# Two-layer trunk: gated state-space scan, dilated attention, then causal attention

A Trainium2 kernel in Tile, and a series of changes to it. Each change is traced through the code, then its result is given.

`trunk_kernel` records every operation in a `Plan`, which collects the operation's predecessors and tiles; `order` then places the operations per engine and gives tiles their slots, and `emit` issues them in that order under `tc.manual_schedule()`. Weight tiles arrive by DMA in `raw`, are split into `whi` and `wlo`, and each projection sums three products in PSUM. PSUM is eight one-bank tiles: three under the tag "acc" and five under "x". In each attention step `scores` writes the two heads of a pair to different PSUM tiles from operands at partitions 0 and 64, and VectorE and ScalarE turn them into unnormalised probabilities in "p" tiles. A slot returns to its tag's free list only when the tile's last counted user has been placed.

## The inputs

The reference program's inputs, by name, type and shape:

~~~text
x: float32 [1, 256, 1024]
even_norm_w: float32 [1, 1024]
even_w_in: float32 [1, 1024, 8208]
even_conv_w: float32 [1, 2048, 4]
even_conv_b: float32 [1, 2048]
even_dt_bias: float32 [1, 16]
even_a_log: float32 [1, 16]
even_d_skip: float32 [1, 16]
even_ssd_norm_w: float32 [1, 1024]
even_q_norm: float32 [1, 64]
even_k_norm: float32 [1, 64]
even_w_out: float32 [1, 1536, 1024]
odd_norm_w: float32 [1, 1024]
odd_w_in: float32 [1, 1024, 4096]
odd_q_norm: float32 [1, 64]
odd_k_norm: float32 [1, 64]
odd_w_out: float32 [1, 1024, 1024]
~~~

## The kernel

This version passes the check below. Parts that the changes do not touch are left out, as marked.

~~~python
import heapq
from collections import deque
from contextlib import ExitStack, contextmanager
import numpy as np
import concourse.bass as bass
import concourse.tile as tile
from concourse import mybir
from concourse._compat import with_exitstack
F32 = mybir.dt.float32
F32R = mybir.dt.float32r
AF = mybir.ActivationFunctionType
ALU = mybir.AluOpType
AX = mybir.AxisListType
PSUM = bass.MemoryType.PSUM
DRAM = bass.MemoryType.DRAM
D = 1024
S = 256
P = 128
NT = 2
KD = D // P
EPS = 1e-6
NSH = 16
NEV = 8208
Z0, XS0, B0, C0, DT0, Q0, K0, V0, G0 = 0, 1024, 2048, 2560, 3072, 3088, 4624, 6160, 7696
M_G0, M_G1, M_G2, M_CB, TRI, IDN, ROPE = 0, 384, 512, 640, 1024, 1280, 1408
NCONST = ROPE + 4 * 32
R_SSD, R_CB, R_QK, R_CW, R_DTB = 0, 8, 24, 28, 92
NROWS = 93
NWARM = 11
FIRST = 3
PAIRS = 2
NK2, NP384, NRAW, NW, AHEAD = 15, 18, 3, 3, 2
ORDER0 = "q2 v0 k01_0 B C xs1 xs0 z1 dt q01_0 z0 v1 k2 k01_1 v2 q01_1 g".split()
ORDER1 = "q0 k0 v0 g0 q1 k1 v1 g1".split()
PARTS0, PARTS1 = ((0, 8), (8, 4)), ((0, 4), (4, 4))
def weight_tiles():
    def tok(w, cols, k0=0, nk=KD):
        return [(w, k0 + h, 4, 512, cols) for h in range(0, nk, 4)]
    def fm(w, c, n=512):
        return [(w, 0, 8, 256, [(c + h, 256)]) for h in range(0, n, 256)]
    i0, i1, o0, o1 = "even_w_in", "odd_w_in", "even_w_out", "odd_w_out"
    out = lambda w, parts: [t for k0, n in parts for c in range(2) for t in tok(w, [(512 * c, 512)], k0, n)]
    l0 = {"B": fm(i0, B0), "C": fm(i0, C0), "g": fm(i0, G0), "dt": []}
    for h in range(2):
        l0[f"xs{h}"], l0[f"z{h}"] = fm(i0, XS0 + 512 * h), fm(i0, Z0 + 512 * h)
    for n, b in (("q", Q0), ("k", K0)):
        l0[f"{n}2"] = tok(i0, [(b + 1024, 512)])
        for h in range(2):
            l0[f"{n}01_{h}"] = tok(i0, [(b + 256 * h, 256), (b + 512 + 256 * h, 256)])
    for g in range(3):
        l0[f"v{g}"] = tok(i0, [(V0 + 512 * g, 512)])
    l1 = {f"{n}{c}": tok(i1, [(1024 * j + 512 * c, 512)]) for j, n in enumerate("qkv") for c in range(2)}
    l1 |= {f"g{c}": fm(i1, 3072 + 512 * c) for c in range(2)}
    return ([t for n in ORDER0 for t in l0[n]] + out(o0, PARTS0) + [t for n in ORDER1 for t in l1[n]] + out(o1, PARTS1))
def laid_out(arrays):
    out = np.empty((len(weight_tiles()), P, 2048), np.float32)
    for i, (name, k0, nk, _, cols) in enumerate(weight_tiles()):
        w = np.asarray(arrays[name])[0, P * k0:P * (k0 + nk)]
        w = np.concatenate([w[:, c:c + n] for c, n in cols], axis=1)
        out[i] = w.reshape(nk, P, -1).transpose(1, 0, 2).reshape(P, 2048)
    return out
class View:
    def __init__(self, tile_, ap):
        self.tile, self.ap = tile_, ap
    def _on(self, ap):
        return View(self.tile, ap)
    @property
    def shape(self):
        return self.ap.shape
    def __getitem__(self, key):
        return self._on(self.ap[key])
    def rearrange(self, s, **k):
        return self._on(self.ap.rearrange(s, **k))
    def bitcast(self, dt):
        return self._on(self.ap.bitcast(dt))
    def unsqueeze(self, a):
        return self._on(self.ap.unsqueeze(a))
    def to_broadcast(self, shape):
        return self._on(self.ap.to_broadcast(shape))
    def pattern(self, offset, ap):
        return self._on(bass.AP(self.ap.tensor, self.ap.offset + offset, ap))
    def region(self):
        t = self.tile
        if t.whole:
            return slice(0, 1), np.zeros(1, np.int64)
        (pitch, np_), free = self.ap.ap[0], self.ap.ap[1:]
        p0, e0 = divmod(self.ap.offset, t.pitch)
        idx = np.array([e0])
        for st, n in free:
            if st:
                idx = (idx[:, None] + st * np.arange(n)[None, :]).ravel()
        return slice(p0 // 32, (p0 + np_ - 1) // 32 + 1), idx
    def place(self):
        ap = self.ap
        if self.tile.tag.name == "scratch":
            return ap
        return bass.AP(self.tile.buffer(ap.dtype), ap.offset, ap.ap)
class LogicalTile:
    def __init__(self, tag, whole):
        self.tag, self.whole = tag, whole
        self.pitch = tag.pitch
        n = 1 if whole else self.pitch
        self.last = np.full((1 if whole else 4, n), -1, np.int64)
        self.readers = []
        self.seq = len(tag.tiles)
        tag.tiles.append(self)
        self.users = 0
        self.end = 0.0
        self.slot = None
    def buffer(self, dt):
        return self.tag.buffer(self.slot, dt)
class Tag:
    def __init__(self, name, bufs):
        self.name, self.bufs, self.tiles = name, bufs, []
        self.next = 0
        self.free = [(0.0, i) for i in range(len(bufs))]
        self.views = {}
        self.pitch = bufs[0].shape[-1] if len(bufs[0].shape) == 2 else None
    def buffer(self, i, dt):
        if (i, dt) not in self.views:
            b = self.bufs[i]
            self.views[i, dt] = (b if b.dtype == dt else b.bitcast(dt)).tensor
        return self.views[i, dt]
class Op:
    __slots__ = ("engine", "method", "args", "kw", "preds", "succs", "tiles", "cost", "done", "prio", "left",
                 "ready", "start", "end", "seq", "lanes", "shape", "group")
class Recorder:
    def __init__(self, plan, name):
        self._plan, self._name = plan, name
    def __getattr__(self, method):
        return lambda *args, **kw: self._plan.record(self._name, method, args, kw)
def free_size(ap):
    n = 1
    for d in ap.shape[1:]:
        n *= d
    return n
class Plan:
    ENGINES = ("pe", "act", "dve", "pool", "sp")
    DMA_RATE = 330.0
    DMA_LATENCY = 2500.0
    LATENCY = {"pe": 110.0, "act": 60.0, "dve": 60.0, "pool": 110.0, "sp": 80.0}
    GAP = 12.0
    SWITCH = 150.0
    HOLD = 0.0
    def __init__(self, nc, sbuf, psum):
        self.nc, self.sbuf, self.psum = nc, sbuf, psum
        self.ops, self.tags, self.groups = [], {}, []
        self.delay, self.earliest = 0, 0.0
        for e in self.ENGINES:
            setattr(self, e, Recorder(self, e))
    def tag(self, name, bufs, n, dt, space):
        if name not in self.tags:
            pool = {"sb": self.sbuf, "ps": self.psum}[space]
            self.tags[name] = Tag(name, [pool.tile([128, n], dt, name=f"{name}_{i}") for i in range(bufs)])
        return self.tags[name]
    def tile(self, shape, name, bufs=1, n=None, dt=F32, space="sb"):
        size = 1
        for d in shape[1:]:
            size *= d
        tag = self.tag(name, bufs, n or size, dt, space)
        t = LogicalTile(tag, space == "ps")
        v = View(t, tag.bufs[0][:shape[0], :size])
        if len(shape) == 3:
            v = v.rearrange("p (a b) -> p a b", a=shape[1])
        elif len(shape) == 4:
            v = v.rearrange("p (a b c) -> p a b c", a=shape[1], b=shape[2])
        return v
    def scratch(self, ap):
        tag = Tag("scratch", [ap])
        return View(LogicalTile(tag, True), ap)
    @contextmanager
    def group(self):
        first = len(self.ops)
        yield
        self.groups.append([op.seq for op in self.ops[first:] if op.engine == "pe"])
    @contextmanager
    def later(self, n):
        self.delay += n
        yield
        self.delay -= n
    @contextmanager
    def not_before(self, ns):
        self.earliest = ns
        yield
        self.earliest = 0.0
    def record(self, engine, method, args, kw):
        op = Op()
        op.engine, op.method, op.args, op.kw = engine, method, args, kw
        op.seq = len(self.ops)
        op.prio = op.seq + self.delay
        op.ready = self.earliest
        op.group = None
        outs = [args[0]] + ([kw["accum_out"]] if kw.get("accum_out") is not None else [])
        if method == "tensor_tensor_reduce":
            outs.append(args[7])
        ins = [a for a in list(args[1:]) + [v for k, v in kw.items() if k != "accum_out"]
               if isinstance(a, View) and not any(a is o for o in outs)]
        preds, tiles = set(), []
        for v in ins:
            self.touch(op, v, False, preds, tiles)
        for v in outs:
            if isinstance(v, View):
                self.touch(op, v, True, preds, tiles)
        preds.discard(-1)
        preds.discard(op.seq)
        op.preds, op.tiles, op.succs = preds, tiles, []
        for t in tiles:
            t.users += 1
        op.cost, op.done = self.price(op, outs, ins)
        self.ops.append(op)
    def touch(self, op, v, write, preds, tiles):
        t = v.tile
# ... lines 213 to 282 left out
    def order(self):
# ... lines 284 to 300 left out
        for op in ops:
            if not op.left:
                heapq.heappush(waiting[op.engine], (op.ready, op.seq))
        todo, now, order = len(ops), 0.0, []
        while todo:
            moved = False
            for e in self.ENGINES:
# ... lines 308 to 347 left out
                elif e == "sp":
                    size = max(a.ap.nbytes() if isinstance(a, View) else a.nbytes() for a in op.args)
                    dma = max(dma, now + 1300.0) + max(size / self.DMA_RATE, 60.0)
                    op.end = dma + self.DMA_LATENCY - 1300.0
                else:
                    op.end = now + op.done
                order.append(op)
                for t in op.tiles:
                    t.users -= 1
                    t.end = max(t.end, op.end)
                    if not t.users and t.slot is not None:
                        t.tag.free.append((t.end + self.LATENCY[e], t.slot))
                for s in op.succs:
                    n = ops[s]
                    n.left -= 1
                    if n.engine == op.engine == "pe":
                        n.ready = max(n.ready, op.start)
                    else:
                        n.ready = max(n.ready, op.end + self.LATENCY[n.engine])
                    if not n.left:
                        heapq.heappush(waiting[n.engine], (n.ready, s))
            if moved:
                continue
            nxt = [free[e] for e in self.ENGINES if avail[e] and free[e] > now]
            nxt += [waiting[e][0][0] for e in self.ENGINES if waiting[e] and waiting[e][0][0] > now]
            for tag in self.tags.values():
                nxt += [f[0] for f in tag.free if f[0] > now]
            nxt += [max(waiting[e][0][0], free[e]) for e in self.ENGINES if waiting[e] and free[e] > now]
            if not nxt:
                blocked = [min(avail[e]) for e in self.ENGINES if avail[e]]
                raise RuntimeError(f"no buffer for {[(ops[b[1]].engine, ops[b[1]].method, [t.tag.name for t in ops[b[1]].tiles]) for b in blocked]}")
            now = min(nxt)
        self.total = max(op.end for op in ops)
        return order
    def choose(self, avail, run, shape, now):
# ... lines 383 to 421 left out
    def take(self, tiles):
        for t in sorted({t for t in tiles if t.slot is None}, key=lambda t: t.seq):
            if t.tag.name == "scratch":
                continue
            f = min(t.tag.free)
            t.tag.free.remove(f)
            t.slot = f[1]
    def emit(self, tc):
        order = self.order()
        eng = {"pe": self.nc.tensor, "act": self.nc.scalar, "dve": self.nc.vector, "pool": self.nc.gpsimd,
               "sp": self.nc.sync}
        real = lambda a: a.place() if isinstance(a, View) else a
        with tc.manual_schedule():
            for op in order:
                getattr(eng[op.engine], op.method)(*[real(a) for a in op.args],
                                                   **{k: real(v) for k, v in op.kw.items()})
def host_constants():
    c = np.zeros((P, NCONST), np.float32)
    p = np.arange(P)[:, None]
    j = np.arange(S)[None, :]
    def blocks(valid):
        lo = valid(p, j[:, :P])
        hi = valid(p + P, j)
        return np.concatenate([lo, hi], axis=1)
# ... lines 446 to 470 left out
def trunk_kernel(ctx: ExitStack, tc: tile.TileContext, x, tiles_host, dtw_host, norms, xt_host, params, bparams, consts, causal_mask, out):
    nc = tc.nc
    pool = ctx.enter_context(tc.tile_pool(name="sb", bufs=1))
    dram = ctx.enter_context(tc.tile_pool(name="dr", bufs=1, space=DRAM))
    psum = ctx.enter_context(tc.tile_pool(name="ps", bufs=1, space=PSUM))
    plan = Plan(nc, pool, psum)
    pe, act, dve, gps, sp = plan.pe, plan.act, plan.dve, plan.pool, plan.sp
    count = [0]
    def sb(shape, dt=F32, tag=None, bufs=1, name=None):
        count[0] += 1
        return plan.tile(shape, tag or f"{name}_{count[0]}", bufs, dt=dt)
    def k2():
        return sb([P, 512], tag="k2", bufs=NK2)
    def p384():
        return sb([P, 384], tag="p", bufs=NP384)
    def pst(tag, shape=(P, 512)):
        tag, bufs = ("acc", 3) if tag == "acc" else ("x", 5)
        return plan.tile(shape, tag, bufs, n=512, space="ps")
    heads8 = lambda v: v.rearrange("p (h e) -> p h e", h=8)
    two = lambda v: v.rearrange("p (f s) -> p f s", f=2)
    flat = lambda v: v.rearrange("p a b -> p (a b)")
    specs, wq, wpos = weight_tiles(), [], [0]
    def load_split(between=()):
        i = len(wq)
        _, _, nk, n, _ = specs[i]
        between = list(between)
        raw = sb([P, nk, n], tag="raw", bufs=NRAW)
        pieces = (512, 512, 1024) if i == 0 else (1024, 1024)
        c = 0
        for size in pieces:
            sl = slice(c, c + size)
            c += size
            sp.dma_start(flat(raw)[:, sl], tiles_host[i, :, sl])
            if between:
                between.pop(0)()
        hi = sb([P, nk, n], F32R, tag="whi", bufs=NW)
        lo = sb([P, nk, n], F32R, tag="wlo", bufs=NW)
        k = 0
        for size in pieces:
            sl = slice(k, k + size // n)
            k += size // n
            act.copy(hi[:, sl, :], raw[:, sl, :])
            dve.tensor_tensor(lo[:, sl, :], raw[:, sl, :], hi[:, sl, :].bitcast(F32), ALU.subtract)
        wq.append((hi, lo))
    def weights():
        i = wpos[0]
        wpos[0] += 1
        while len(wq) < min(i + AHEAD + 1, len(specs)):
            load_split()
        return wq[i]
    xv = x[0].rearrange("(t p) d -> p t d", p=P)
    xt = {}
    xh = sb([P, KD, S], F32R, name="xh")
    xl = sb([P, KD, S], F32R, name="xl")
    cst = sb([P, NCONST], name="cst")
    ident = cst[:, IDN:IDN + P]
# ... lines 527 to 529 left out
    def load_x(t):
        for h in range(2):
            xt[t, h] = k2()
            sp.dma_start(xt[t, h], xv[:, t, 512 * h:512 * h + 512])
    def rstd_pow(dst, src, scale, eps=None):
        gps.tensor_scalar(dst, src, scale, EPS if eps is None else eps, ALU.mult, ALU.add)
        gps.tensor_tensor(dst, dst, nhalf[:, :src.shape[-1]], ALU.pow)
    class Rows:
        def __init__(self, of):
            self.of, self.r, self.eps = of, [None] * NT, [None] * NT
    ncol = sb([P, 2 * KD], name="ncol")
    all1 = sb([P, P], name="all1")
    def rms(t, rows):
        ssq = sb([P, 2], tag="ssqx", bufs=2)
        for h in range(2):
            act.activation(k2(), xt[t, h], AF.Square, accum_out=ssq[:, h:h + 1])
        r = sb([P, 3], tag="rx", bufs=4)
        dve.tensor_tensor(r[:, 0:1], ssq[:, 0:1], ssq[:, 1:2], ALU.add)
        rstd_pow(r[:, 1:2], r[:, 0:1], 1.0 / D)
        dve.tensor_scalar(r[:, 2:3], r[:, 0:1], EPS / D, EPS * EPS, ALU.mult, ALU.add)
        rows.r[t], rows.eps[t] = r[:, 1:2], r[:, 2:3]
    def along_tokens(cols):
        n = len(cols)
        d = sb([P, 512], tag="k2", bufs=NK2)
        for i, c in enumerate(cols):
            dve.tensor_scalar(d[:, P * i:P * i + P], ident, c, None, ALU.mult)
        rp = pst("s")
        pe.matmul(rp[:, :P * n], all1, d[:, :P * n], start=True, stop=True)
        return rp
    def split_scaled(hi, lo, src, col):
        act.activation(hi, src, AF.Copy, scale=col)
        dve.scalar_tensor_tensor(lo, src, col, hi.bitcast(F32), ALU.mult, ALU.subtract)
    def enter(t, h, layer):
        tp = pst("t", (P, 4, P))
        for i in range(4):
            pe.transpose(tp[:, i, :], xt[t, h][:, P * i:P * i + P], ident)
        for i in range(4):
            k, ts_ = 4 * h + i, slice(P * t, P * t + P)
            split_scaled(xh[:, k, ts_], xl[:, k, ts_], tp[:, i, :], ncol[:, KD * layer + k:KD * layer + k + 1])
    def mm3(acc, a, b, first, last):
        pe.matmul(acc, a[0], b[0], start=first, stop=False)
        pe.matmul(acc, a[0], b[1], start=False, stop=False)
        pe.matmul(acc, a[1], b[0], start=False, stop=last)
    blocks = lambda v: v.rearrange("p (i b) -> p b i", b=2)
    def proj_tok(rows_of, t_first=False, perm=False):
        accs = [pst("acc") for _ in range(NT)]
        w = {}
        order = [(i, t) for i in range(2) for t in range(NT)]
# ... lines 578 to 590 left out
    def proj_fm():
        acc = pst("acc", (P, 2, S))
        wh, wl = weights()
        for f in range(2):
            fs = slice(P * f, P * f + P)
            for k in range(KD):
                first, last = k == 0, k == KD - 1
                pe.matmul(acc[:, f, :], wh[:, k, fs], xh[:, k, :], start=first, stop=False)
                pe.matmul(acc[:, f, :], wh[:, k, fs], xl[:, k, :], start=False, stop=False)
                pe.matmul(acc[:, f, :], wl[:, k, fs], xh[:, k, :], start=False, stop=last)
        return acc
    def silu_fm(scale=None):
        acc = proj_fm()
        if scale is not None:
            a = two(k2())
            dve.tensor_tensor(a, acc, scale.unsqueeze(1).to_broadcast([P, 2, S]), ALU.mult)
            acc = a
        th = two(k2())
        act.activation(th, acc, AF.Tanh, scale=0.5)
        g = two(k2())
        dve.scalar_tensor_tensor(g, th, 1.0, acc, ALU.add, ALU.mult)
        return g
    def split(src):
        hi, lo = (sb([P, S], F32R, tag="mix", bufs=24) for _ in range(2))
        act.copy(hi, src)
        dve.tensor_tensor(lo, src, hi.bitcast(F32), ALU.subtract)
        return hi, lo
    def out_proj(mix, parts, finish, by_column=(), halves=False):
        accs, half_accs, nk = {}, [], len(mix)
        for k0, n in parts:
            w = {}
            last = k0 + n == nk
            def run(t, c, k, cols=slice(0, 512)):
                h, l = mix[k]
                ts_ = slice(P * t, P * t + P)
                wh, wl = w[c, (k - k0) // 4]
                kk = (k - k0) % 4
                mm3(accs[t, c], (h[:, ts_], l[:, ts_]), (wh[:, kk, cols], wl[:, kk, cols]), k == 0, k == nk - 1)
            def run_halves(k, hf):
                accs[NT - 1, 1] = half_accs[hf]
                run(NT - 1, 1, k, slice(256 * hf, 256 * hf + 256))
# ... lines 632 to 663 left out
    def settle():
        for item in list(posts):
            name, deps, fn = item
            if item in posts and deps <= done:
                posts.remove(item)
                fn()
                done.add(name)
                settle()
    def run_steps(steps, order, after=lambda i: None):
        for i, n in enumerate(order):
            fn = steps[n]
            fn()
            done.add(n)
            after(i)
            settle()
        assert not posts
# ... lines 680 to 715 left out
    def dt_path():
# ... lines 717 to 763 left out
        cd = plan.scratch(dram.tile([16, S], F32, name="cd", tag="cd"))
# ... lines 765 to 782 left out
    def conv_step(name, i):
        def fn():
            state[name] = conv_block(i) + conv_block(i + 1)
        return fn
    def cb():
        cbm = []
        for g in range(4):
            Bg, Cg = state["B"][g], state["C"][g]
            cp = pst("s")
            pe.matmul(cp[:, 0:256], Bg[:, 0:P], Cg[:, 0:S], start=True, stop=True)
            pe.matmul(cp[:, 256:384], Bg[:, P:S], Cg[:, P:S], start=True, stop=True)
            m = p384()
            dve.tensor_tensor(m, cp[:, :384], cst[:, M_CB:M_CB + 384], ALU.mult)
            cbm.append(m)
        state["cbm"] = cbm
    def xs_tok(hf):
        def fn():
            xs, dt = state[f"xs{hf}"], state["dt"]
            out = []
            for t in range(NT):
                tp = pst("t")
                for b in range(4):
                    pe.transpose(tp[:, P * b:P * b + P], xs[b][:, P * t:P * t + P], ident)
                xd = heads8(k2())
                dve.tensor_tensor(xd, heads8(tp), dt[:, t, 8 * hf:8 * hf + 8].unsqueeze(2).to_broadcast([P, 8, 64]),
                                  ALU.mult)
                out.append(xd)
            state[f"xdt{hf}"] = out
        return fn
    def z_step(hf):
        def fn():
            state[f"z{hf}"] = [silu_fm() for _ in range(2)]
        return fn
    def ssd(hf):
        def fn():
            xs, xdt, gates, ncs, cd = (state[n] for n in (f"xs{hf}", f"xdt{hf}", f"z{hf}", "ncs", "cd"))
            ysq = sb([P, NT, 2], name=f"ysq{hf}")
            sqs, ys = [], []
            for gg in range(2):
                g = 2 * hf + gg
                csb = sb([P, 4, S], tag="qkT", bufs=4)
                sp.dma_start(csb, cd.pattern(4 * g * S, [[0, P], [S, 4], [1, S]]))
                ms = []
                for h in range(4 * g, 4 * g + 4):
                    m = p384()
                    for sl, st in ((slice(0, 256), 0), (slice(256, 384), 1)):
                        dve.tensor_scalar(m[:, sl], csb[:, h % 4, P * st:], ncs[:, st, h:h + 1], 0.0, ALU.add, ALU.min)
                    act.activation(m, m, AF.Exp)
                    dve.tensor_tensor(m, m, state["cbm"][g], ALU.mult)
                    ms.append(m)
                yp = two(pst("s"))
                with plan.group():
                    for i in range(2):
                        for st, (c0, n, l0) in enumerate(((0, 256, 0), (256, 128, 128))):
                            for j in range(2):
                                pe.matmul(yp[64 * j:64 * j + 64, i, l0:l0 + n], xdt[st][:, 4 * gg + 2 * i + j, :],
                                          ms[2 * i + j][:, c0:c0 + n], start=st == 0, stop=st == 1)
                for i in range(2):
                    bb = 2 * gg + i
                    b = 4 * hf + bb
                    y = xs[bb][:, :S]
                    dve.scalar_tensor_tensor(y, y, dcol[:, b:b + 1], yp[:, i, :], ALU.mult, ALU.add)
                    dve.tensor_tensor(y, y, gates[bb // 2][:, bb % 2, :], ALU.mult)
                    sq = p384()[:, :S]
                    act.activation(sq, y, AF.Square)
                    sqs.append(sq)
                    ys.append(y)
                dve.tensor_tensor(sq, sqs[bb - 1], sq, ALU.add)
                qp = pst("o")
                for t in range(NT):
                    pe.matmul(qp[:, t:t + 1], sq[:, P * t:P * t + P], ones, start=True, stop=True)
                dve.tensor_copy(ysq[:, :, gg], qp[:, 0:2])
            rstd_pow(flat(ysq), flat(ysq), 1.0 / (256 * 16))
            ybc = two(along_tokens([ysq[:, t, gg:gg + 1] for gg in range(2) for t in range(NT)]))
            for bb in range(4):
                b = 4 * hf + bb
                y = ys[bb]
                dve.scalar_tensor_tensor(y, y, nw4[:, b:b + 1], ybc[:, bb // 2, :], ALU.mult, ALU.mult)
                state["mix", b] = split(y)
        return fn
    def qk_chunk(kind, rows, t_first=False, norm=slice(0, 0)):
        accs = proj_tok(rows, t_first)
        T = sb([P, 4, S], tag="qkT", bufs=4)
        tab, rs = rope[kind], []
        for t in range(NT):
            acc = accs[t]
            raw = heads8(k2())
            act.copy(flat(raw), acc)
            sq = heads8(k2())
            act.activation(flat(sq), acc, AF.Square)
            r = sb([P, 8], tag="rq", bufs=12)
            dve.tensor_reduce(r, sq, AX.X, ALU.add)
            rstd_pow(r, r, 1.0 / 64, rows.eps[t])
            rs.append(r)
            h = slice(0, 8) if kind % 2 else norm
            n = h.stop - h.start
            if n:
                dve.tensor_tensor(raw[:, h, :], raw[:, h, :], r[:, h].unsqueeze(2).to_broadcast([P, n, 64]), ALU.mult)
            t1 = sb([P, 8, 16], tag="t1", bufs=2)
            t2 = sb([P, 8, 16], tag="t2", bufs=2)
            dve.tensor_tensor(t1, raw[:, :, 0:16], tab[:, 0, t, :].unsqueeze(1).to_broadcast([P, 8, 16]), ALU.mult)
            pitch = raw.ap.ap[0][0]
            swapped = raw.pattern(8, [[pitch, P], [64, 8], [-8, 2], [1, 8]])
            dve.tensor_tensor(t2.rearrange("p h (i e) -> p h i e", i=2), swapped,
                              tab[:, 1, t, :].rearrange("p (i e) -> p i e", i=2).unsqueeze(1).to_broadcast([P, 8, 2, 8]),
                              ALU.mult)
            dve.tensor_tensor(raw[:, :, 0:16], t1, t2, ALU.add)
            tp = pst("t", (P, 4, P))
            for i in range(4):
                pe.transpose(tp[:, i, :], flat(raw)[:, P * i:P * i + P], ident)
            act.activation(T[:, :, P * t:P * t + P], tp, AF.Copy, scale=qkcol[:, kind:kind + 1])
        return T, rs
    TILES = ((0, slice(0, 128)), (1, slice(128, 384)))
    BLOCKS = ((0, slice(0, 128)), (1, slice(128, 256)))
    def scores(todo):
        banks, room = [], 0
        for *_, dilated in todo:
            size = 256 if dilated else 384
            if room < size:
                pair, room = [pst("s") for _ in range(2)], 512
            banks.append([v[:, 512 - room:512 - room + size] for v in pair])
            room -= size
        out = [[p384() for _ in range(2)] for _ in todo]
        with plan.group():
            for ((qT, _), (kT, _), j, _, _, dilated), sps in zip(todo, banks):
                for t, sl in BLOCKS if dilated else TILES:
                    for i in range(2):
                        a, b = (v[64 * i:64 * i + 64, j // 2, :] for v in (qT, kT))
                        if dilated:
                            pe.matmul(sps[i][:, sl], blocks(a)[:, t], blocks(b)[:, t], start=True, stop=True)
                        else:
                            pe.matmul(sps[i][:, sl], a[:, P * t:P * t + P], b[:, 0:P * t + P], start=True, stop=True)
        for ((_, qr), _, j, mask, stats, dilated), sps, pts in zip(todo, banks, out):
            for i in range(2):
                for t, sl in BLOCKS if dilated else TILES:
                    mn, den = stats[i][t]
                    dve.tensor_tensor_reduce(pts[i][:, sl], sps[i][:, sl], mask[:, 0:128] if dilated else mask[:, sl],
                                             1.0 if dilated else qr[t][:, j + i:j + i + 1], 3e38, ALU.add, ALU.min, mn)
                    act.activation(pts[i][:, sl], pts[i][:, sl], AF.Exp, bias=mn, scale=-1.0, accum_out=den)
        return out
    def p_transposed(pt, c, dilated=False):
        n = 2 if dilated else 3
        for t, sl in BLOCKS if dilated else TILES:
            dve.tensor_scalar(pt[:, sl], pt[:, sl], c[t], 0.5, ALU.mult, ALU.mult)
        tp = pst("t")
        for i in range(n):
            pe.transpose(tp[:, P * i:P * i + P], pt[:, P * i:P * i + P], ident)
        pT = p384()
        act.copy(pT[:, :P * n], tp[:, :P * n])
        return pT
    def pv(op, pTs, vs, first, last, dilated=False):
        for kt, (c0, n, l0) in enumerate(((0, 128, 0), (128, 128, 0)) if dilated else ((0, 256, 0), (256, 128, 128))):
            for j in range(2):
                o = op[64 * j:64 * j + 64, :]
                o = blocks(o)[:, kt] if dilated else o[:, l0:l0 + n]
                pe.matmul(o, vs[j][kt], pTs[j][:, c0:c0 + n], start=first and kt == 0, stop=last and kt == 1)
    def v_chunk(rows, perm=False):
        accs = proj_tok(rows, perm=perm)
        vt = []
        for t in range(NT):
            v = heads8(k2())
            if rows.r[t] is None:
                act.copy(flat(v), accs[t])
            else:
                act.activation(flat(v), accs[t], AF.Copy, scale=rows.r[t])
            vt.append(v)
        return vt
    def gate_out(op, g2):
        o = p384()[:, :S]
        dve.tensor_tensor(o, op, g2, ALU.mult)
        return split(o)
    masks = {0: cst[:, M_G0:M_G0 + 384]}
    masks[1], masks[2] = (cst[:, m:m + 128] for m in (M_G1, M_G2))
    pts, s0, sd, coef = {}, {}, {}, {}
    for hf in range(2):
        s0[hf] = sb([P, NT, 8], name=f"s0{hf}")
        sd[hf] = [sb([P, 2, 8], name=f"s{g}{hf}") for g in (1, 2)]
    def slot_scores(g, pr, q, k, j):
        hf, c = pr // 2, 2 * (pr % 2)
        st = s0[hf] if g == 0 else sd[hf][g - 1]
        views = [[(st[:, t, c + i:c + i + 1], st[:, t, 4 + c + i:5 + c + i]) for t in range(2)] for i in range(2)]
        return q, k, j, masks[g], views, g > 0
    def merge(hf):
        def fn():
            tok = plan.scratch(dram.tile([S, 8], F32, name=f"tok{hf}", tag=f"tok{hf}"))
            blk = plan.scratch(dram.tile([S, 8], F32, name=f"blk{hf}", tag=f"blk{hf}"))
            mine = sb([P, 2, 8], name=f"mine{hf}")
            theirs = {"tok": sb([P, NT, 8], name=f"in_tok{hf}"), "blk": sb([P, 2, 8], name=f"in_blk{hf}")}
            sp.dma_start(tok.pattern(0, [[8, P], [8 * P, NT], [1, 8]]), s0[hf])
            sp.dma_start(theirs["blk"], tok.pattern(0, [[16, P], [8, 2], [1, 8]]))
            a, b = sd[hf]
            dve.tensor_tensor(mine[:, :, 0:4], a[:, :, 0:4], b[:, :, 0:4], ALU.min)
            e = [sb([P, 2, 4], name=f"e{g}{hf}") for g in range(2)]
            t = sb([P, 2, 4], name=f"t{hf}")
            for g in range(2):
                dve.tensor_tensor(e[g], mine[:, :, 0:4], sd[hf][g][:, :, 0:4], ALU.subtract)
                act.activation(e[g], e[g], AF.Exp)
            dve.tensor_tensor(mine[:, :, 4:8], e[0], a[:, :, 4:8], ALU.mult)
            dve.tensor_tensor(t, e[1], b[:, :, 4:8], ALU.mult)
            dve.tensor_tensor(mine[:, :, 4:8], mine[:, :, 4:8], t, ALU.add)
            sp.dma_start(blk.pattern(0, [[16, P], [8, 2], [1, 8]]), mine)
            sp.dma_start(theirs["tok"], blk.pattern(0, [[8, P], [8 * P, NT], [1, 8]]))
            for side, own in (("tok", s0[hf]), ("blk", mine)):
                ot = theirs[side]
                m, eo, et, z = (sb([P, 2, 4], name=f"{n}{side}{hf}") for n in ("m", "eo", "et", "z"))
                dve.tensor_tensor(m, own[:, :, 0:4], ot[:, :, 0:4], ALU.min)
                for x_, y_ in ((eo, own), (et, ot)):
                    dve.tensor_tensor(x_, m, y_[:, :, 0:4], ALU.subtract)
                    act.activation(x_, x_, AF.Exp)
                dve.tensor_tensor(z, eo, own[:, :, 4:8], ALU.mult)
                dve.tensor_tensor(et, et, ot[:, :, 4:8], ALU.mult)
                dve.tensor_tensor(z, z, et, ALU.add)
                dve.reciprocal(z, z)
                dve.tensor_tensor(eo, eo, z, ALU.mult)
                if side == "tok":
                    coef[0, hf] = eo
                else:
                    for g in range(2):
                        dve.tensor_tensor(e[g], e[g], eo, ALU.mult)
                        coef[g + 1, hf] = e[g]
        return fn
    def dil_pair(pr):
        def fn():
            op = pst("o")
            todo = []
            for g in range(3):
                cf, c = coef[g, pr // 2], 2 * (pr % 2)
                pTs = [p_transposed(pts[g, pr][j], [cf[:, t, c + j:c + j + 1] for t in range(2)], g > 0)
                       for j in range(2)]
                vs = [[state[f"v{g}"][t][:, 2 * pr + j, :] for t in range(NT)] for j in range(2)]
                todo.append((pTs, vs, g == 0, g == 2, g > 0))
            with plan.group():
                for args in todo:
                    pv(op[:, :S], *args)
            o = p384()[:, :S]
            act.copy(o, op[:, :S])
            state["o", pr] = o
        return fn
    def dil_gate(pr):
        def fn():
            o = state["o", pr]
            dve.tensor_tensor(o, o, state["g"][pr // 2][:, pr % 2, :], ALU.mult)
            state["mix", 8 + pr] = split(o)
        return fn
    def qk_step(name, kind, **kw):
        def fn():
            state[name] = qk_chunk(kind, now["x"], **kw)
        return fn
    def v_step(name, perm=False):
        def fn():
            state[name] = v_chunk(now["x"], perm)
        return fn
    def g_step(name):
        def fn():
            state[name] = [silu_fm(now["scale"]) for _ in range(2)]
        return fn
    def scores01(s):
        def fn():
            for g in (1, 0):
                prs = (2 * s, 2 * s + 1)
                got = scores([slot_scores(g, 2 * s + pr, state[f"q01_{s}"], state[f"k01_{s}"], 4 * g + 2 * pr) for pr in range(2)])
                pts[g, prs[0]], pts[g, prs[1]] = got
        return fn
    def scores2(s):
        def fn():
            prs = (2 * s, 2 * s + 1)
            for pr, pt in zip(prs, scores([slot_scores(2, pr, state["q2"], state["k2"], 2 * pr) for pr in prs])):
                pts[2, pr] = pt
        return fn
    steps0 = {
        "B": conv_step("B", 4),
        "C": conv_step("C", 6),
        "xs0": conv_step("xs0", 0),
        "xs1": conv_step("xs1", 2),
# ... lines 1057 to 1061 left out
        "k01_1": qk_step("k01_1", 1),
        "q2": qk_step("q2", 0, norm=slice(0, 8)),
        "k2": qk_step("k2", 1),
        "v0": v_step("v0"),
        "v1": v_step("v1", True),
        "v2": v_step("v2", True),
        "g": g_step("g"),
        "dt": dt_path,
# ... lines 1070 to 1086 left out
    def load_xf(j):
        sp.dma_start(flat(xf[j]), xt_host[j])
        for f in range(2):
            k = 2 * j + f
            split_scaled(*entry[k], xf[j][:, f, :], ncol[:, k:k + 1])
# ... lines 1092 to 1108 left out
    def normalise():
        rp = along_tokens(first.r)
        for j in range(4):
            for f in range(2):
                k = 2 * j + f
                dve.scalar_tensor_tensor(xf[j][:, f, :], xf[j][:, f, :], ncol[:, k:k + 1], rp[:, :S], ALU.mult, ALU.mult)
            hs = xh[:, 2 * j:2 * j + 2, :]
            act.copy(hs, xf[j])
            dve.tensor_tensor(xl[:, 2 * j:2 * j + 2, :], xf[j], hs.bitcast(F32), ALU.subtract)
    def switch(n):
        if n == FIRST - 2:
            normalise()
            with plan.not_before(21000.0):
                sp.dma_start(cst[:, :IDN], consts[:, :IDN])
        if n == FIRST - 1:
            now["x"] = normal
# ... lines 1125 to 1147 left out
    def add_x(t, c, acc):
        dve.tensor_tensor(xt[t, c], xt[t, c], acc, ALU.add)
        enter(t, c, 1)
        if c == 1:
            rms(t, later)
    out_proj([state["mix", k] for k in range(12)], PARTS0, add_x, (0, 1))
    rp = along_tokens(later.r)
    scale = k2()[:, :S]
    act.copy(scale, rp[:, :S])
    now.update(x=later, scale=scale)
    done.clear()
    pts1 = {}
    sp.dma_start(cmask, causal_mask)
    def scores1(c):
        def fn():
            for j0 in range(0, 8, 2 * PAIRS):
                todo, sts = [], []
                for j in range(j0, j0 + 2 * PAIRS, 2):
                    st = sb([P, 3, 2, 2], tag="st", bufs=8)
                    views = [[(st[:, 0, i, t:t + 1], st[:, 1, i, t:t + 1]) for t in range(NT)] for i in range(2)]
                    todo.append((state[f"Q{c}"], state[f"K{c}"], j, cmask, views, False))
                    sts.append(st)
                for (_, _, j, *_), st, pt in zip(todo, sts, scores(todo)):
                    dve.reciprocal(st[:, 2], st[:, 1])
                    pts1[8 * c + j] = (pt, st)
        return fn
    def pairs1(c):
        def fn():
            for j in range(0, 8, 2):
                pt, st = pts1[8 * c + j]
                pTs = [p_transposed(pt[i], [st[:, 2, i, t:t + 1] for t in range(NT)]) for i in range(2)]
                op = pst("o")
                with plan.group():
                  pv(op[:, :S], pTs, [[state[f"V{c}"][t][:, j + i, :] for t in range(NT)] for i in range(2)], True, True)
                state["mix1", 4 * c + j // 2] = gate_out(op[:, :S], state[f"G{c}"][j // 4][:, (j // 2) % 2, :])
        return fn
    for c in range(2):
# ... lines 1185 to 1187 left out
    def store(t, c, acc, half=None):
        for h in range(2) if half is None else (half,):
            sl = slice(256 * h, 256 * h + 256)
            dve.tensor_tensor(xt[t, c][:, sl], xt[t, c][:, sl], acc[:, sl] if half is None else acc, ALU.add)
            sp.dma_start(ov[:, t, 512 * c + 256 * h:512 * c + 256 * h + 256], xt[t, c][:, sl])
    out_proj([state["mix1", k] for k in range(8)], PARTS1, store, (1,), True)
    plan.emit(tc)
_WEIGHTS = ['even_w_in', 'even_w_out', 'odd_w_in', 'odd_w_out']
def kernel(**inputs):
# ... lines 1197 to 1217 left out
    for name, a in given.items():
        arrays[f"in_{name}_dram"] = a
        args.append(nc.dram_tensor(f"in_{name}_dram", a.shape, mybir.dt.from_np(a.dtype), kind="ExternalInput").ap())
    args.append(nc.dram_tensor("out_0_dram", (1, S, D), F32, kind="ExternalOutput").ap())
# ... lines 1222 to 1226 left out
~~~

## The check

Each version is built for the chip and then run in the instruction-level simulator with its race detector on. The run must end, and the outputs must be finite and agree with the reference within bounds. A version can fail by a data race (a PSUM bank conflict among them), a semaphore race, a deadlock, NaN or inf, wrong values, a read of memory that it has not written, or a refusal by the build. The simulator fills memory that was never written with NaN and refuses most reads of bytes that still belong to an earlier tile. Tile gives a tile its slot at its first write; tiles of one tag take their slots in the order in which the code first writes them, while other ready work may be reordered; a deadlock over slots is found when the kernel is built.

## Change 1, to the kernel above

~~~diff
--- before.py
+++ after.py
@@ -894,32 +894,25 @@
         return T, rs
     TILES = ((0, slice(0, 128)), (1, slice(128, 384)))
     BLOCKS = ((0, slice(0, 128)), (1, slice(128, 256)))
-    def scores(todo):
-        banks, room = [], 0
-        for *_, dilated in todo:
-            size = 256 if dilated else 384
-            if room < size:
-                pair, room = [pst("s") for _ in range(2)], 512
-            banks.append([v[:, 512 - room:512 - room + size] for v in pair])
-            room -= size
-        out = [[p384() for _ in range(2)] for _ in todo]
+    def scores(q, k, j, mask, stats, dilated=False):
+        (qT, qr), (kT, _) = q, k
+        sps, pts = [pst("s") for _ in range(2)], [p384() for _ in range(2)]
+        parts = BLOCKS if dilated else TILES
         with plan.group():
-            for ((qT, _), (kT, _), j, _, _, dilated), sps in zip(todo, banks):
-                for t, sl in BLOCKS if dilated else TILES:
-                    for i in range(2):
-                        a, b = (v[64 * i:64 * i + 64, j // 2, :] for v in (qT, kT))
-                        if dilated:
-                            pe.matmul(sps[i][:, sl], blocks(a)[:, t], blocks(b)[:, t], start=True, stop=True)
-                        else:
-                            pe.matmul(sps[i][:, sl], a[:, P * t:P * t + P], b[:, 0:P * t + P], start=True, stop=True)
-        for ((_, qr), _, j, mask, stats, dilated), sps, pts in zip(todo, banks, out):
-            for i in range(2):
-                for t, sl in BLOCKS if dilated else TILES:
-                    mn, den = stats[i][t]
-                    dve.tensor_tensor_reduce(pts[i][:, sl], sps[i][:, sl], mask[:, 0:128] if dilated else mask[:, sl],
-                                             1.0 if dilated else qr[t][:, j + i:j + i + 1], 3e38, ALU.add, ALU.min, mn)
-                    act.activation(pts[i][:, sl], pts[i][:, sl], AF.Exp, bias=mn, scale=-1.0, accum_out=den)
-        return out
+            for t, sl in parts:
+                for i in range(2):
+                    a, b = (v[64 * i:64 * i + 64, j // 2, :] for v in (qT, kT))
+                    if dilated:
+                        pe.matmul(sps[i][:, sl], blocks(a)[:, t], blocks(b)[:, t], start=True, stop=True)
+                    else:
+                        pe.matmul(sps[i][:, sl], a[:, P * t:P * t + P], b[:, 0:P * t + P], start=True, stop=True)
+        for i in range(2):
+            for t, sl in parts:
+                mn, den = stats[i][t]
+                dve.tensor_tensor_reduce(pts[i][:, sl], sps[i][:, sl], mask[:, 0:128] if dilated else mask[:, sl],
+                                         1.0 if dilated else qr[t][:, j + i:j + i + 1], 3e38, ALU.add, ALU.min, mn)
+                act.activation(pts[i][:, sl], pts[i][:, sl], AF.Exp, bias=mn, scale=-1.0, accum_out=den)
+        return pts
     def p_transposed(pt, c, dilated=False):
         n = 2 if dilated else 3
         for t, sl in BLOCKS if dilated else TILES:
@@ -961,7 +954,7 @@
         hf, c = pr // 2, 2 * (pr % 2)
         st = s0[hf] if g == 0 else sd[hf][g - 1]
         views = [[(st[:, t, c + i:c + i + 1], st[:, t, 4 + c + i:5 + c + i]) for t in range(2)] for i in range(2)]
-        return q, k, j, masks[g], views, g > 0
+        pts[g, pr] = scores(q, k, j, masks[g], views, g > 0)
     def merge(hf):
         def fn():
             tok = plan.scratch(dram.tile([S, 8], F32, name=f"tok{hf}", tag=f"tok{hf}"))
@@ -1038,16 +1031,14 @@
         return fn
     def scores01(s):
         def fn():
-            for g in (1, 0):
-                prs = (2 * s, 2 * s + 1)
-                got = scores([slot_scores(g, 2 * s + pr, state[f"q01_{s}"], state[f"k01_{s}"], 4 * g + 2 * pr) for pr in range(2)])
-                pts[g, prs[0]], pts[g, prs[1]] = got
+            for pr in range(2):
+                for g in range(2):
+                    slot_scores(g, 2 * s + pr, state[f"q01_{s}"], state[f"k01_{s}"], 4 * g + 2 * pr)
         return fn
     def scores2(s):
         def fn():
-            prs = (2 * s, 2 * s + 1)
-            for pr, pt in zip(prs, scores([slot_scores(2, pr, state["q2"], state["k2"], 2 * pr) for pr in prs])):
-                pts[2, pr] = pt
+            for pr in (2 * s, 2 * s + 1):
+                slot_scores(2, pr, state["q2"], state["k2"], 2 * pr)
         return fn
     steps0 = {
         "B": conv_step("B", 4),
@@ -1160,16 +1151,11 @@
     sp.dma_start(cmask, causal_mask)
     def scores1(c):
         def fn():
-            for j0 in range(0, 8, 2 * PAIRS):
-                todo, sts = [], []
-                for j in range(j0, j0 + 2 * PAIRS, 2):
-                    st = sb([P, 3, 2, 2], tag="st", bufs=8)
-                    views = [[(st[:, 0, i, t:t + 1], st[:, 1, i, t:t + 1]) for t in range(NT)] for i in range(2)]
-                    todo.append((state[f"Q{c}"], state[f"K{c}"], j, cmask, views, False))
-                    sts.append(st)
-                for (_, _, j, *_), st, pt in zip(todo, sts, scores(todo)):
-                    dve.reciprocal(st[:, 2], st[:, 1])
-                    pts1[8 * c + j] = (pt, st)
+            for j in range(0, 8, 2):
+                st = sb([P, 3, 2, 2], tag="st", bufs=8)
+                pt = scores(state[f"Q{c}"], state[f"K{c}"], j, cmask, [[(st[:, 0, i, t:t + 1], st[:, 1, i, t:t + 1]) for t in range(NT)] for i in range(2)])
+                dve.reciprocal(st[:, 2], st[:, 1])
+                pts1[8 * c + j] = (pt, st)
         return fn
     def pairs1(c):
         def fn():
~~~

The change makes `scores` handle one pair per call, gives each dilated call two PSUM tiles of its own, and issues the group 0 and 1 calls pair by pair. Two things are to be checked: whether the "x" and "p" slots cover every tile live at once so that `order` finds a schedule, and whether each `pts` and `pts1` entry gets the tiles and statistics its later reader expects.

One call of `scores` makes `sps` with `[pst("s") for _ in range(2)]`, fills both tiles with four matmuls and reads them in four `dve.tensor_tensor_reduce` operations. No later line reads them, so a call needs two of five "x" slots; two 384-column entries in one call needed four. Each head has its own bank, so operands at partitions 0 and 64 write different banks. The second `start=True` in a bank clears bits, not data (the Trainium skill, "PSUM — Partial Sum Buffer"), and nothing accumulates there later. For "p", `scores01` makes 2 × 2 × 2 = 8 tiles, `scores2` four and `scores1` eight, the counts of the kernel above, with the same readers. The slots cover the demand.

`slot_scores` stores the returned two-head list under `pts[g, pr]`, and `dil_pair` reads `pts[g, pr][j]`. Minima go to columns `c + i` and sums to `4 + c + i`; `merge` reads 0:4 and 4:8. In `scores1` the call fills `st[:, 1]` before `dve.reciprocal`, and `pairs1` reads key `8 * c + j`. Every reader finds its own tiles.

Verdict: it passes the check.

Result: the version passed the check.

## Change 2, on top of change 1

~~~diff
--- before.py
+++ after.py
@@ -818,40 +818,39 @@
             xs, xdt, gates, ncs, cd = (state[n] for n in (f"xs{hf}", f"xdt{hf}", f"z{hf}", "ncs", "cd"))
             ysq = sb([P, NT, 2], name=f"ysq{hf}")
             sqs, ys = [], []
-            for gg in range(2):
+            for bb in range(4):
+                b, gg = 4 * hf + bb, bb // 2
                 g = 2 * hf + gg
-                csb = sb([P, 4, S], tag="qkT", bufs=4)
-                sp.dma_start(csb, cd.pattern(4 * g * S, [[0, P], [S, 4], [1, S]]))
+                if bb % 2 == 0:
+                    csb = sb([P, 4, S], tag="qkT", bufs=4)
+                    sp.dma_start(csb, cd.pattern(4 * g * S, [[0, P], [S, 4], [1, S]]))
                 ms = []
-                for h in range(4 * g, 4 * g + 4):
+                for h in (2 * b, 2 * b + 1):
                     m = p384()
                     for sl, st in ((slice(0, 256), 0), (slice(256, 384), 1)):
                         dve.tensor_scalar(m[:, sl], csb[:, h % 4, P * st:], ncs[:, st, h:h + 1], 0.0, ALU.add, ALU.min)
                     act.activation(m, m, AF.Exp)
                     dve.tensor_tensor(m, m, state["cbm"][g], ALU.mult)
                     ms.append(m)
-                yp = two(pst("s"))
+                yp = pst("s")
                 with plan.group():
-                    for i in range(2):
-                        for st, (c0, n, l0) in enumerate(((0, 256, 0), (256, 128, 128))):
-                            for j in range(2):
-                                pe.matmul(yp[64 * j:64 * j + 64, i, l0:l0 + n], xdt[st][:, 4 * gg + 2 * i + j, :],
-                                          ms[2 * i + j][:, c0:c0 + n], start=st == 0, stop=st == 1)
-                for i in range(2):
-                    bb = 2 * gg + i
-                    b = 4 * hf + bb
-                    y = xs[bb][:, :S]
-                    dve.scalar_tensor_tensor(y, y, dcol[:, b:b + 1], yp[:, i, :], ALU.mult, ALU.add)
-                    dve.tensor_tensor(y, y, gates[bb // 2][:, bb % 2, :], ALU.mult)
-                    sq = p384()[:, :S]
-                    act.activation(sq, y, AF.Square)
-                    sqs.append(sq)
-                    ys.append(y)
-                dve.tensor_tensor(sq, sqs[bb - 1], sq, ALU.add)
-                qp = pst("o")
-                for t in range(NT):
-                    pe.matmul(qp[:, t:t + 1], sq[:, P * t:P * t + P], ones, start=True, stop=True)
-                dve.tensor_copy(ysq[:, :, gg], qp[:, 0:2])
+                  for st, (c0, n, l0) in enumerate(((0, 256, 0), (256, 128, 128))):
+                    for j in range(2):
+                        pe.matmul(yp[64 * j:64 * j + 64, l0:l0 + n], xdt[st][:, 2 * bb + j, :], ms[j][:, c0:c0 + n],
+                                  start=st == 0, stop=st == 1)
+                y = xs[bb][:, :S]
+                dve.scalar_tensor_tensor(y, y, dcol[:, b:b + 1], yp[:, :S], ALU.mult, ALU.add)
+                dve.tensor_tensor(y, y, gates[bb // 2][:, bb % 2, :], ALU.mult)
+                sq = p384()[:, :S]
+                act.activation(sq, y, AF.Square)
+                sqs.append(sq)
+                ys.append(y)
+                if bb % 2:
+                    dve.tensor_tensor(sq, sqs[bb - 1], sq, ALU.add)
+                    qp = pst("o")
+                    for t in range(NT):
+                        pe.matmul(qp[:, t:t + 1], sq[:, P * t:P * t + P], ones, start=True, stop=True)
+                    dve.tensor_copy(ysq[:, :, gg], qp[:, 0:2])
             rstd_pow(flat(ysq), flat(ysq), 1.0 / (256 * 16))
             ybc = two(along_tokens([ysq[:, t, gg:gg + 1] for gg in range(2) for t in range(NT)]))
             for bb in range(4):
~~~

The change restructures `ssd` to loop over four blocks, each making two `ms` tiles and its own `yp`, instead of two groups of four heads. Two things are to be checked: whether `csb`, loaded at even `bb`, keeps its slot and holds the right `h % 4` rows at odd `bb`, and whether the "p" and "x" slots suffice with `sqs[bb - 1]` held across the next block.

A block takes heads `(2 * b, 2 * b + 1)` with `b` equal to `4 * hf + bb`, so `h % 4` is 0 and 1 at even `bb`, 2 and 3 at odd `bb`. The DMA at even `bb` brings the four rows from `4 * g * S`, and `g` is the same for both blocks. All eight `dve.tensor_scalar` reads count in `t.users`, and the slot is freed only `if not t.users`. No other "qkT" tile is made between the two blocks, so in the order of the code one `csb` is in use at a time, as in the version it starts from.

At odd `bb`, two `ms` tiles and `sqs[bb - 1]` make three "p" tiles; four `ms` were held at once earlier. `yp` is one "x" tile, last read by `dve.scalar_tensor_tensor` before `pst("o")`. Its two heads write partitions 0-63 and 64-127, and a start clears bits only in the quadrants written (the Trainium skill, "PSUM — Partial Sum Buffer"). The `st == 1` matmul therefore adds to its own head's columns 128:256. Slots and sums both hold.

Verdict: it passes the check.

Result: the version passed the check.

## Change 3, to the kernel above

~~~diff
--- before.py
+++ after.py
@@ -1038,10 +1038,9 @@
         return fn
     def scores01(s):
         def fn():
-            for g in (1, 0):
-                prs = (2 * s, 2 * s + 1)
-                got = scores([slot_scores(g, 2 * s + pr, state[f"q01_{s}"], state[f"k01_{s}"], 4 * g + 2 * pr) for pr in range(2)])
-                pts[g, prs[0]], pts[g, prs[1]] = got
+            for pr in range(2):
+                got = scores([slot_scores(g, 2 * s + pr, state[f"q01_{s}"], state[f"k01_{s}"], 4 * g + 2 * pr) for g in range(2)])
+                pts[0, 2 * s + pr], pts[1, 2 * s + pr] = got
         return fn
     def scores2(s):
         def fn():
~~~

The change makes `scores01` call `scores` once per pair with groups 0 and 1 together, where it called it once per group with both pairs. Two things are to be checked: whether `got` is unpacked into `pts` in the order in which `todo` lists the groups, and whether the bank packing for a 384-column entry followed by a 256-column one fits the five "x" slots.

`scores` builds `out` with one two-head list per entry of `todo`, and the comprehension lists entries `for g in range(2)`. So `got` holds group 0 first and group 1 second, the order of `pts[0, 2 * s + pr], pts[1, 2 * s + pr]`. Two calls fill the four keys that four entries filled before. Each entry carries its own `4 * g + 2 * pr`, mask and `views`: group 0 writes `s0[s]`, group 1 `sd[s][0]`, both from column `2 * pr`. `dil_pair` finds the right heads under each key.

In the packing, the first entry has `size` 384 against `room` 0, takes a pair and leaves 128. The second has 256, which exceeds 128, so it takes another pair from column 0. That is four of five "x" tiles, the same peak as two 384-column entries. Head `i` always writes `pair[i]`, so matmuls from partitions 0 and 64 write different banks, and those within a bank use the same rows. The "p" tiles number 2 × 2 × 2 = 8, as before. The slots suffice.

Verdict: it passes the check.

Result: the version passed the check.

## Change 4, on top of change 3

~~~diff
--- before.py
+++ after.py
@@ -895,13 +895,13 @@
     TILES = ((0, slice(0, 128)), (1, slice(128, 384)))
     BLOCKS = ((0, slice(0, 128)), (1, slice(128, 256)))
     def scores(todo):
-        banks, room = [], 0
+        banks = []
         for *_, dilated in todo:
-            size = 256 if dilated else 384
-            if room < size:
-                pair, room = [pst("s") for _ in range(2)], 512
-            banks.append([v[:, 512 - room:512 - room + size] for v in pair])
-            room -= size
+            if dilated:
+                bank = pst("s")
+                banks.append([bank[:, S * i:S * i + S] for i in range(2)])
+            else:
+                banks.append([pst("s") for _ in range(2)])
         out = [[p384() for _ in range(2)] for _ in todo]
         with plan.group():
             for ((qT, _), (kT, _), j, _, _, dilated), sps in zip(todo, banks):
~~~

The change drops the packing by `room` and puts both heads of a dilated entry into halves of one PSUM tile, while other entries take two tiles each. Two things are to be checked: whether matmuls whose operands start at partitions 0 and 64 never write one bank at the same time, and whether `start=True` on one half of `bank` leaves the other half's scores intact.

For a dilated entry `sps[0]` and `sps[1]` are now columns 0:256 and 256:512 of one `bank`, which is 512 fp32 columns: one PSUM bank. The loop runs `i` innermost, so in `scores01` group 1 (`4 * g + 2 * pr` is 4 for `pr` 0) the matmul with operands at `v[0:64]` writes columns 0:128 and the next, with operands at `v[64:128]`, writes columns 256:384. Both cover all 128 output partitions.

Both are on `pe`, no other engine touches the bank in between, and between two `pe` operations `order` asks only for `n.ready = max(n.ready, op.start)`. Operands 64 rows deep at partitions 0 and 64 are two row tiles of the array, which run concurrently. The Trainium skill, "PSUM — Partial Sum Buffer", says that such writes to one bank and quadrant collide, with no exception for disjoint columns, and that software must order them. Nothing here does.

`start=True` clears bits rather than data, and no matmul accumulates in `bank`, so the second place holds. The unordered pair of writes remains a PSUM collision, on the chip as well.

Verdict: it fails with a data race.

Result: the version failed with a data race.

~~~text
PsumBankConflict: PSUM bank conflict (core 0): PE WRITE(x_0_97) and the earlier PE WRITE(x_0_97) both use PSUM bank 0, partitions 0-31, and nothing orders them: the earlier instruction is PE instruction #893 and engine PE is only synchronized with PE instructions through #872. PSUM collision: two Tensor Engine matmuls from different row tiles (stationary operands at SBUF partitions 0 and 64, tiling mode 64x128) write the same PSUM bank quadrant (partitions 0-127 and 0-127) without ordering. The PE array runs different row tiles of one tiling mode concurrently; on trn2 this is NRT error 1004 (PSUM_COLLISION) at 4 or more fp32 columns per matmul and silently wrong sums at 1-2 columns. Order the two with a semaphore wait, or put them on different banks. (neuron-cc's scheduler fences such pairs, in a pass concourse does not run; Tile serializes the accesses to each PSUM bank.)
[cut]
~~~
